# A change to a kernel

A Trainium2 kernel in raw Bass. Each change is traced through the code before it is run; then its result is given, and at the end why.

## The inputs

From the reference program:

~~~python
D_MODEL = 1024
BATCH = 1
SEQ = 512
DEPTH = 2
DEC_BATCH = 8
DEC_SEQ = 1
PAST_LEN = 1024
PAGE_SIZE = 128
N_EVEN = (DEPTH + 1) // 2
N_ODD = DEPTH // 2
FOX_HEADS = 8
FOX_HEAD_DIM = 64
FOX_DIM = FOX_HEADS * FOX_HEAD_DIM
Q_BLOCK = 128
CONV_CH = D_MODEL // 2
CONV_GROUPS = 8
CONV_WIDTH = 31
RET_HEADS = 4
RET_KEY_DIM = D_MODEL // RET_HEADS
RET_VAL_DIM = 2 * D_MODEL // RET_HEADS
RET_CHUNK = 128
FFN_HIDDEN = -(-8 * D_MODEL // (3 * 256)) * 256
EVEN_IN = 3 * FOX_DIM + FOX_HEADS + 2 * CONV_CH
ODD_IN = 2 * RET_HEADS * RET_KEY_DIM + 2 * RET_HEADS * RET_VAL_DIM
EPS = 1e-6
ROPE_BASE = 10000.0
kernel_name = 'fox_conformer_retnet_adaln_step'
~~~

The reference program's inputs, by name, type and shape:

~~~text
x_prompt: float32 [1, 512, 1024]
x_sample: float32 [8, 1, 1024]
cache_k: float32 [1, 80, 128, 8, 64]
cache_v: float32 [1, 80, 128, 8, 64]
cache_logf: float32 [1, 80, 128, 8]
state_conv: float32 [1, 8, 30, 512]
state_ret: float32 [1, 8, 4, 256, 512]
page_table: int32 [8, 8]
c_prompt: float32 [1, 1024]
c_sample: float32 [8, 1024]
ada_w: float32 [2, 1024, 6144]
ada_b: float32 [2, 6144]
norm_mix_g: float32 [2, 1024]
norm_ffn_g: float32 [2, 1024]
w_in_even: float32 [1, 1024, 2568]
b_forget: float32 [1, 8]
conv_w: float32 [1, 31, 512]
conv_b: float32 [1, 512]
conv_norm_g: float32 [1, 512]
conv_norm_b: float32 [1, 512]
w_out_even: float32 [1, 1024, 1024]
w_in_odd: float32 [1, 1024, 6144]
ret_norm_g: float32 [1, 2048]
w_out_odd: float32 [1, 2048, 1024]
w_ffn_gate: float32 [2, 1024, 2816]
w_ffn_up: float32 [2, 1024, 2816]
w_ffn_down: float32 [2, 2816, 1024]
final_norm_g: float32 [1024]
~~~

## The kernel

This version passes the check below. Parts that the changes do not touch are left out, as marked.

~~~python
import math
from contextlib import ExitStack
import concourse.bass as bass
import concourse.mybir as mybir
import numpy as np
P = 128
D = 1024
KD = D // P
L = 512
TB = L // P
NB = 8
T = NB + L
# ... lines 13 to 16 left out
PAGES = PAST // P
NPG = NB * PAGES
CW = 31
RH = 4
DK = 256
DV = 512
# ... lines 23 to 33 left out
C_KDEC = C_SIN + T
C_END = C_KDEC + TB * RH
N_IN_EVEN = 0
N_OUT_EVEN = 20
# ... lines 38 to 40 left out
HEAD_BLOCKS = 12
# ... lines 42 to 49 stand in the diff
        out.append((at, at + 2 * tiles))
# ... lines 51 to 54 left out
def state_at(h, q):
# ... lines 56 to 61 stand in the diff
    for layer in range(2):
        down = ffn_starts(layer)[2][1]
# ... lines 64 to 68 left out
V_ADAB = V_ROWS
# ... lines 70 to 76 stand in the diff
    jobs += norm(0) + [(("ada", g), "D") for g in range(ADA_FIRST)] + [(("flT", c), "A") for c in range(2)] + [("fl", "D")]
# ... lines 78 to 80 left out
    jobs += [(("ada", g), "D") for g in range(ADA_FIRST, ADA_ATT)]
# ... lines 82 to 86 left out
    for h in range(HEADS):
        if h + 1 < HEADS:
            jobs += [(("ckb", h + 1), "A")]
        for q in range(TB):
            jobs += [(("pt", h, q), "A")]
            if h + 1 < HEADS:
                jobs += [(("s", h + 1, q), "D")]
# ... lines 94 to 112 stand in the diff
            jobs += [(("rkn", h, tb), "A") for tb in range(TB)]
# ... lines 114 to 130 left out
        jobs = psum_jobs()
# ... lines 132 to 139 left out
    def bank(self, name):
        return self.index[name] % 4
# ... lines 142 to 149 left out
    def up(self, instruction, sem):
        instruction.then_inc(sem, 1)
        self.count[sem.name] = self.count.get(sem.name, 0) + 1
    def skip(self, sem, n):
        self.count[sem.name] = self.count.get(sem.name, 0) + n
    def own(self, sem, back=0):
# ... lines 156 to 158 left out
def build(nc, A):
# ... lines 160 to 162 left out
    jobs = Jobs()
    at = [(nc.sbuf_base + 63) // 64 * 64]
    def sb(name, shape, dtype=f32):
        t = nc.alloc_sbuf_tensor_at(name, shape, dtype, offset=at[0])
        at[0] += (math.prod(shape[1:]) * 4 + 31) // 32 * 32
        assert at[0] <= nc.sbuf_usable_end, (name, at[0])
        return t
    X = sb("X", [P, KD, T])
    con = sb("con", [P, C_END])
# ... lines 172 to 174 left out
    raw = sb("raw", [P, 4, KD, P])
# ... lines 176 to 181 left out
    cT = sb("cT", [P, KD, 9])
# ... lines 183 to 200 left out
    scratch_end = max(at[0], free_at + 10 * 512 * 4)
    at[0] = h_at
    xn = sb("xn", [P, TB, D])
    xsn = sb("xsn", [NB, D])
# ... lines 205 to 207 left out
    at[0] = scratch_end
# ... lines 209 to 220 left out
    at[0] = scratch_end
# ... lines 222 to 225 left out
    at[0] = scaled_at
    flt = sb("flt", [HEADS, T])
    at[0] = vt_at
# ... lines 229 to 231 left out
    at[0] = vt_at
    AT = sb("AT", [P, 4, T])
    at[0] = g_at
    CV = sb("CV", [P, 4, T])
    at[0] = gl_at
    CR = sb("CR", [8, T])
    back = sb("back", [8, 4 * P])
    at[0] = h_at
# ... lines 240 to 243 left out
    at[0] = h_at + NB * 512 * 4
    sq4 = sb("sq4", [P, 4, T])
    at[0] = free_at
    SS = sb("SS", [P, TB, 512])
    kp = sb("kp", [P, 4, 512])
    prod = sb("prod", [P, 2, 512])
    assert at[0] <= scratch_end
    at[0] = free_at
# ... lines 252 to 254 left out
    at[0] = h_at + NB * 512 * 4
    vp = sb("vp", [P, 8, 512])
    at[0] = gate_at
# ... lines 258 to 263 stand in the diff
    ckb = sb("ckb", [P, 2, L])
# ... lines 265 to 267 left out
    at[0] = us_at
    qsn = sb("qsn", [NB, 512])
    cum8 = sb("cum8", [HEADS, L])
    at[0] = even_end
# ... lines 272 to 277 left out
    at[0] = ko_at
    lg = sb("lg", [NPG, P * HEADS])
    vts = sb("vts", [P, 4, NB])
    at[0] = free_at
# ... lines 282 to 286 left out
    RVT = sb("RVT", [P, 4, T])
# ... lines 288 to 292 left out
    so = sb("so", [P, 2, DV])
# ... lines 294 to 300 left out
    at[0] = raw_at
    AD = sb("AD", [P, TB, L])
    at[0] = raw_at
    st_a = sb("st_a", [P, 2, 2, DV])
    at[0] = qkr_at
    st_q = sb("st_q", [P, 2, 2, DV])
    at[0] = rvn_at
    RSQ = sb("RSQ", [P, 4, T])
    at[0] = g_at
# ... lines 310 to 313 left out
    with ctx:
        def sem(name):
# ... lines 316 to 325 stand in the diff
        stage_stored = [sem(f"stage_stored{i}") for i in range(2)]
        out_done, v_stored = sem("out_done"), sem("v_stored")
        block_done, ada_used, job_done = sem("block_done"), sem("ada_used"), sem("job_done")
        ada_taken = sem("ada_taken")
# ... lines 330 to 332 left out
        emptied = {"A": sem("emptied_act"), "D": sem("emptied_dve")}
# ... lines 334 to 340 left out
        g_ready, dve_step, lf_dve = sem("g_ready"), sem("dve_step"), sem("lf_dve")
# ... lines 342 to 347 left out
        pair_dve = sem("pair_dve")
        pad_ready, p_ready, prod_ready = sem("pad_ready"), sem("p_ready"), sem("prod_ready")
# ... lines 350 to 355 left out
        cache_k = A["cache_k"][0].rearrange("n p h d -> n p (h d)")
        cache_v = A["cache_v"][0].rearrange("n p h d -> n p (h d)")
        def page(eng, g, cache, ring, j, arrived):
            n = eng.value_load(pt_row[0:1, ds(g, 1)], min_val=0, max_val=cache.shape[0] - 1)
            eng.dma_start(ring[:, j, :], cache[ds(n, 1), :, :].rearrange("o p n -> p (o n)")).then_inc(arrived[j], 16)
# ... lines 361 to 367 left out
        def wait_job(eng, name):
            eng.wait_ge(job_done, jobs.done(name))
        def wait_emptied(eng, name):
            e, n = jobs.emptied(name)
            eng.wait_ge(emptied[e], n)
# ... lines 373 to 386 left out
        L_OF = (0, 0, 1, 1)
        def raw_count(n, ada=False):
# ... lines 389 to 398 stand in the diff
            if h < RH - 1 or b < 2:
# ... lines 400 to 411 left out
        def _(pe):
            def open_job(name):
                i = jobs.index[name]
                if i >= 4:
                    pe.wait_ge(emptied[jobs.engine[i - 4]], jobs.nth[i - 4])
                return Jp[i % 4]
            def close(mm):
# ... lines 419 to 434 stand in the diff
                mm = turn(bank[:, k * 9:(k + 1) * 9], cn_silu[:, k * P:(k + 1) * P], 9)
# ... lines 436 to 438 left out
            turn(bank[:, 0:V_ROWS], rows_v[:], V_ROWS)
            turn(bank[:, V_ADAB:V_ADAB + N_ADA], rows_a[:], N_ADA)
# ... lines 441 to 446 left out
            def norm(i):
                pe.wait_ge(sq_used, (KD - 2) * (i + 1))
                banks = [open_job(("ss", i, c)) for c in range(2)]
                def mean(c, src, **kw):
                    return pe.matmul(banks[c][:, 0:CH], con[:, C_MEAN:C_MEAN + 1].broadcast_to((P, P)),
                                     src[:, c * CH:(c + 1) * CH], **kw)
                for c in range(2):
                    mean(c, sqa, start=True, stop=False)
# ... lines 455 to 460 stand in the diff
                if j == 0 and g >= 2:
                    pe.wait_ge(ada_taken, g - 1)
                pe.wait_ge(raw_loaded[j], raw_count(m, ada=True))
                for k in range(KD):
                    mm = pe.matmul(Gp[g % 2][0:9, 0, j * P:(j + 1) * P], cT[:, k, :], raw[:, j, k, :],
                                   start=k == 0, stop=k == KD - 1)
# ... lines 467 to 473 stand in the diff
            def ada_groups(first, end, begun=0):
                for g in range(first, end):
                    for j in range(4 if g >= first + begun else 0):
                        ada_block(4 * g + j)
                    if g > first:
                        ada_turn(g - 1)
                ada_turn(end - 1)
            wait_emptied(pe, "cT")
# ... lines 482 to 490 left out
            def first_pair(ready, before, n0, kt, hi, lo, base_a, base_d):
                for k in range(kt):
                    pe.wait_ge(ready, before + k + 1)
                    for j in range(2):
                        if k == 0:
                            slots_free(base_a, base_d - 1 + j)
                            pe.wait_ge(lo_ready, n0 + 1 + j)
# ... lines 498 to 507 left out
            def run(name, n0, bodies, kt, hi, lo, engine, first=None, between=None):
# ... lines 509 to 511 left out
                def body(i, js=range(4)):
                    for j in js:
                        pe.wait_ge(lo_ready, n0 + 4 * i + j + 1)
# ... lines 515 to 540 left out
            def forget_columns():
                wait_emptied(pe, ("flT", 1))
                bank = open_job("fl")
                for b in range(5):
                    c0 = 0 if b == 0 else NB + (b - 1) * P
# ... lines 546 to 627 left out
            for h in range(HEADS):
                if h + 1 < HEADS:
                    cum_rows(h + 1)
                for q in range(TB):
                    bank = open_job(("pt", h, q))
                    pe.wait_ge(p_ready, h * TB + q + 1)
                    for b in range(q + 1):
                        mm = turn(bank[:, b * P:(b + 1) * P], SS[:, q, b * P:(b + 1) * P])
                    close(mm)
# ... lines 637 to 643 stand in the diff
                bank = open_job(("o", h))
                wait_emptied(pe, ("pt", h, TB - 1))
                rows = slice(HD * (h % 2), HD * (h % 2) + HD)
                for b in range(TB):
# ... lines 648 to 654 stand in the diff
                mm = turn(bank[:, h * NPG:(h + 1) * NPG], lg[:].rearrange("g (t h) -> g t h", h=HEADS)[:, :, h], NPG)
# ... lines 656 to 658 left out
            pe.matmul(bank[:, :], con[:, C_TRI:C_TRI + P], LT[:].rearrange("p h b g -> p (h b g)"),
# ... lines 660 to 698 left out
            pe.wait_ge(g_ready, 5)
            wait_emptied(pe, ("o", HEADS - 1))
            run("out_even", N_OUT_EVEN, 2, KD, G_hi, G_lo, "D")
            def ffn(layer, i):
# ... lines 703 to 708 stand in the diff
            norm(2)
# ... lines 710 to 729 left out
            def values_of(h, b):
                bank = open_job(("vb", h, b))
                if b == 0:
                    wait_emptied(pe, ("rvs", h))
                close(pe.matmul(bank[:, :], con[0:NB, C_ID + b:C_ID + b + 1].broadcast_to((NB, P)), vsn[:],
                                start=True, stop=True))
            def query(h, b):
                bank = open_job(("so", h, b))
                pe.wait_ge(qs_ready, h + 1)
                pe.wait_ge(st_updated, h * NB + b + 1)
                for d in range(2):
                    mm = pe.matmul(bank[0:NB, :], qz[:, d, b * NB:(b + 1) * NB], state(h, b)[:, d, :],
                                   start=d == 0, stop=d == 1)
# ... lines 743 to 753 stand in the diff
                        over_features("rm", h - 1, (0, 1))
                    elif h > 0 and q == 1:
# ... lines 756 to 765 stand in the diff
                        bank = open_job(("rvn", h, b))
                        for e in range(4):
                            mm = turn(bank[:, e * P:(e + 1) * P], RVT[:, e, NB + b * P:NB + (b + 1) * P])
                        close(mm)
                    rows_of(("rvs", h), RVT)
# ... lines 771 to 808 left out
                if h in (2, RH):
                    pair = 0 if h == 2 else 1
                    pe.wait_ge(g_ready, 27 + 10 * (pair + 1))
# ... lines 812 to 826 left out
        def _(act):
            n = Tally(act)
            def f(out, in_, func, **kw):
                return nc.scalar.activation(out, in_, func, **kw)
# ... lines 831 to 844 left out
# ... lines 845 to 856 stand in the diff
# ... lines 857 to 859 left out
                    n.up(f(sq[:, k % 2, :], X[:, k, :], ACT.Square), sq_ready)
# ... lines 861 to 868 left out
            def split_hi(j, m, kt):
                act.wait_ge(raw_loaded[j], raw_count(m) if isinstance(m, int) else m[0])
                if not isinstance(m, int):
                    act.wait_ge(block_done, m[1])
                elif m >= 4:
                    act.wait_ge(block_done, m - 3)
                f(w_hi[:, j, 0:kt, :], raw[:, j, 0:kt, :], ACT.Copy).then_inc(hi_ready, 1)
# ... lines 876 to 884 left out
            def take_rows(g):
                act.wait_ge(ada_used, 4 * g + 4)
# ... lines 887 to 892 stand in the diff
            for g in range(ADA_FIRST):
                take_rows(g)
            for i in range(2):
                n.up(f(small[:, i, 0:1], one_col, ACT.Copy), slot_act)
# ... lines 897 to 952 left out
            for t in range(4):
                wait_emptied(act, ("cb", t, 1))
                if t >= 2:
                    act.wait_ge(g_ready, t - 1)
# ... lines 957 to 984 left out
            for h in range(HEADS):
# ... lines 986 to 989 left out
                for q in range(TB):
                    wait_job(act, ("pt", h, q))
                    n.up(f(PTS[:, 0:q + 1, q * P:(q + 1) * P],
                           Jp[jobs.bank(("pt", h, q))][:, 0:(q + 1) * P].rearrange("p (b c) -> p b c", c=P),
# ... lines 994 to 1001 stand in the diff
            ahead(N_OUT_EVEN)
            ahead(N_OUT_EVEN + 1)
            wait_job(act, "lt")
            n.up(f(LT[:].rearrange("p h b g -> p (h b g)"), Jp[jobs.bank("lt")][:, :], ACT.Copy), emptied["A"])
            wait_job(act, "cl")
            n.up(f(small[:, 2, :], Jp[jobs.bank("cl")][:, 0:64], ACT.Copy), emptied["A"])
# ... lines 1008 to 1010 left out
            def gates(layer):
                for t, ((_, kt), (n0, n1)) in enumerate(zip(THIRDS, ffn_starts(layer))):
                    base_a, base_d = runs[("gu", layer, t)]
                    g0 = G_FFN[layer] + sum(x for _, x in THIRDS[:t])
                    def body(i, n0=n0, base_d=base_d, g0=g0):
                        for j in range(4):
                            m = n0 + 4 * i + j + 2
                            jj = (j + 2) % 4
# ... lines 1019 to 1025 stand in the diff
                                f(halves(gate[:, j // 2, :]), slot(0), ACT.Silu).then_inc(slot_act, 1)
                            else:
                                act.wait_ge(slot_dve, base_d + 2 * i + j // 2 + 1)
                                f(G_hi[:, ds(2 * i + j // 2, 1), :].rearrange("p o n -> p (o n)"),
                                  full[:, j // 2, :], ACT.Copy).then_inc(ghi_ready, 1)
                    with act.Fori(0, kt // 2 - 1) as i:
# ... lines 1032 to 1038 left out
            for q in range(KD):
# ... lines 1040 to 1048 stand in the diff
                    wait_emptied(act, ("rm", h, 1))
                    for e in range(4):
                        n.up(f(RSQ[:, e, :], RVT[:, e, :], ACT.Square), ret_act)
                elif q == 3:
                    for e in range(4):
                        act.wait_ge(ret_gated, 4 * h + e + 1)
                        n.up(f(G_hi[:, 4 * (h % 2) + e, :], GS[:, e, :], ACT.Copy), ghi_ready)
# ... lines 1056 to 1058 left out
            def decay_state(h, b):
                act.wait_ge(st_loaded[st_slot(h, b)], 16 * st_load(h, b))
                n.up(f(state(h, b), state(h, b), ACT.Copy, scale=GAMMA[h]), st_scaled)
            for h in range(RH + 1):
                for q in range(HEAD_BLOCKS):
                    if h < RH:
                        m = head_start(h) + q
                        ahead(m + 2)
# ... lines 1067 to 1073 stand in the diff
                        src = slot(m)
                        if q == 8 and h > 0:
                            act.wait_ge(g_ready, 27 + 5 * (h - 1) + 4)
                        if q < 2:
                            o = f(halves(QK[:, q, :]), src, ACT.Copy)
                        elif q < 4:
                            o = f(halves(QK[:, q, :]), src, ACT.Copy, scale=DK ** -0.5)
                        elif q < 8:
                            o = f(halves(RVT[:, q - 4, :]), src, ACT.Copy)
                        else:
                            o = f(halves(GS[:, q - 8, :]), src, ACT.Silu)
# ... lines 1085 to 1092 stand in the diff
                    for q in range(KD):
# ... lines 1094 to 1100 left out
                for b in range(TB):
                    wait_job(act, ("rkn", h, b))
                    c0 = C_KDEC + b * RH + h
# ... lines 1104 to 1115 left out
                for e in range(4):
                    if h == RH - 1 and e < 2:
                        decay_state(h, e)
                    wait_job(act, ("ro", h, e))
# ... lines 1120 to 1137 left out
        def _(dve):
# ... lines 1139 to 1143 left out
            def bank_of(name):
                wait_job(dve, name)
                return Jp[jobs.bank(name)]
            def lo(m, j=None, kt=KD):
# ... lines 1148 to 1152 left out
                v.tensor_tensor(w_lo[:, j, 0:kt, :], raw[:, j, 0:kt, :], w_hi[:, j, 0:kt, :].bitcast(f32),
                                ALU.subtract).then_inc(lo_ready, 1)
# ... lines 1155 to 1164 stand in the diff
                bank = bank_of(("sc", g))
# ... lines 1166 to 1175 left out
            def modulate(i):
                layer, second = L_OF[i], i % 2
# ... lines 1178 to 1224 left out
            def ada_mod(g):
                n.up(v.tensor_tensor(mod[:, 4 * g:4 * g + 4, :],
                                     bank_of(("ada", g))[:, 0:36].rearrange("p (m c) -> p m c", c=9),
                                     vec[:, V_ADAB + 4 * g:V_ADAB + 4 * g + 4].unsqueeze(2).broadcast_to((P, 4, 9)),
                                     ALU.add), emptied["D"])
# ... lines 1230 to 1316 left out
            def dots(x):
                for g in range(2 * x, 2 * x + 2):
                    dve.wait_ge(prod_ready, g + 1)
# ... lines 1320 to 1324 left out
            for h in range(HEADS):
                for q in range(TB):
# ... lines 1327 to 1331 left out
                    if ada_turned(x) is not None:
                        ada_mod(ada_turned(x))
                    dots(x)
                rows_ = slice(HD * (h % 2), HD * (h % 2) + HD)
# ... lines 1336 to 1342 stand in the diff
            step(v.memset(EX[:, :, :, 0], 0.0))
            for g in range(1, 8):
                step(v.tensor_tensor(EX[:, :, :, g], EX[:, :, :, g - 1], LT[:, :, :, g - 1], ALU.add))
# ... lines 1346 to 1398 left out
            def ffn(layer, i):
# ... lines 1400 to 1402 left out
                for t, ((_, kt), (n0, n1)) in enumerate(zip(THIRDS, ffn_starts(layer))):
                    base_a, base_d = runs[("gu", layer, t)]
                    done = sum(x for _, x in THIRDS[:t])
                    def body(i, n0=n0, base_a=base_a, done=done):
                        for j in range(4):
# ... lines 1408 to 1412 left out
                            if j % 2 == 0:
                                dve.wait_ge(block_done, n0 + 4 * i + j + 2)
# ... lines 1415 to 1419 left out
                            else:
                                dve.wait_ge(ghi_ready, ghi0 + done + 2 * i + j // 2 + 1)
                                g = ds(2 * i + j // 2, 1)
                                minus_hi(G_lo[:, g, :].rearrange("p o n -> p (o n)"), full[:, j // 2, :],
                                         G_hi[:, g, :].rearrange("p o n -> p (o n)")).then_inc(g_ready, 1)
# ... lines 1425 to 1430 stand in the diff
                        lo(n1 + q + 2)
                        update(q, n1 + q, mod_at(layer, 5))
# ... lines 1433 to 1435 left out
            cos, sin = con[:, C_COS:C_COS + T], con[:, C_SIN:C_SIN + T]
            def rope(x):
                a, b = QK[:, x, :], QK[:, x + 1, :]
                for out, c, s, op in ((x, cos, sin, ALU.subtract), (x + 1, sin, cos, ALU.add)):
                    v.tensor_tensor(QKR[:, out, :], a, c, ALU.mult)
# ... lines 1441 to 1451 stand in the diff
                        n.up(v.tensor_tensor(RVT[:, :, cols], RVT[:, :, cols],
                                             bank[:, 0:CH].unsqueeze(1).broadcast_to((P, 4, CH)), ALU.subtract),
                             emptied["D"])
                elif q == 1:
                    dve.wait_ge(ret_act, 5 * h + 2)
                    n.up(v.tensor_tensor(RSQ[:, 0, :], RSQ[:, 0, :], RSQ[:, 1, :], ALU.add), pair_dve)
                    for c in range(2):
                        n.up(v.tensor_scalar(rsd[:, c * CH:(c + 1) * CH], bank_of(("rv", h, c))[:, 0:CH], EPS, None,
                                             ALU.add), emptied["D"])
                    n.own(emptied["D"])
                    n.up(v.reciprocal(rsd[:], rsd[:]), ret_dve)
                elif q == 2:
                    dve.wait_ge(ret_act, 5 * h + 5)
                    for e in range(4):
                        g = V_RG + 4 * h + e
                        n.up(v.scalar_tensor_tensor(RVT[:, e, :], RVT[:, e, :], vec[:, g:g + 1], rsd[:],
                                                    ALU.mult, ALU.mult), dve_step)
                    for e in range(4):
                        n.own(dve_step, back=3 - e)
                        n.up(v.tensor_tensor(GS[:, e, :], RVT[:, e, :], GS[:, e, :], ALU.mult), ret_gated)
                elif q == 3:
                    for e in range(4):
                        dve.wait_ge(ghi_ready, 26 + 4 * h + e + 1)
                        n.up(minus_hi(G_lo[:, 4 * (h % 2) + e, :], GS[:, e, :], G_hi[:, 4 * (h % 2) + e, :]), g_ready)
            def new_state(h, b):
                if b >= 1 and h < RH - 1:
                    add_row(h, b - 1)
                dve.wait_ge(st_scaled, h * NB + b + 1)
                bank = bank_of(("vb", h, b))
                for d in range(2):
# ... lines 1482 to 1489 stand in the diff
                    n.up(v.tensor_copy(osum[:], bank[0:NB, :]), emptied["D"])
                else:
                    n.own(emptied["D"])
                    n.up(v.tensor_tensor(osum[:], osum[:], bank[0:NB, :], ALU.add), emptied["D"])
# ... lines 1494 to 1507 left out
            def gate_rows(h):
# ... lines 1509 to 1518 left out
                n.up(minus_hi(G_lo[:, tiles, 0:NB], gs_s[:], G_hi[:, tiles, 0:NB]), g_ready)
            step(v.memset(qz[:], 0.0))
            for h in range(RH + 1):
# ... lines 1522 to 1534 stand in the diff
                    n.own(st_updated)
# ... lines 1536 to 1548 left out
                if h < RH:
                    n.own(g_ready)
# ... lines 1551 to 1558 stand in the diff
                        spare_states_left(dve)
                    for q in range(KD):
                        lo(n0 + q + 2)
                        update(q, n0 + q, mod_at(1, 2))
# ... lines 1563 to 1571 left out
        def _(pool):
# ... lines 1573 to 1610 left out
            for h in range(HEADS):
                for q in range(TB):
# ... lines 1613 to 1615 left out
                    for g in range(2 * x, 2 * x + 2):
                        pool.wait_ge(k_page[g % 4], 16 * (g // 4 + 1))
# ... lines 1618 to 1621 left out
                        v.tensor_tensor(prod[:, g % 2, :], kp[:, g % 4, :], QB[:, g // 8, :], ALU.mult).then_inc(prod_ready, 1)
# ... lines 1623 to 1627 left out
                                 bass.IndirectOffsetOnAxis(pt_col[:, 0:1], 0)).then_inc(lg_loaded, 16)
# ... lines 1629 to 1634 stand in the diff
            for b in range(2):
                load_state(0, b)
            for h in range(RH):
                if h == RH - 1:
# ... lines 1639 to 1642 left out
                    wait_job(pool, ("ro", h, 3))
                    load_state(h, 4)
                    load_state(h, 5)
                wait_emptied(pool, ("ro", h, 3))
# ... lines 1647 to 1649 left out
                for b in range(NB):
# ... lines 1651 to 1661 left out
                    wait_job(pool, ("so", h, b))
                    load_state(*nxt)
            spare_states_left(pool)
            sum_squares(3)
# ... lines 1666 to 1676 stand in the diff
                return w[k0 * P:(k0 + kt) * P, ds(c0, P)].rearrange("(k p) m -> p k m", p=P)
            def load(j, src, kt=KD):
                sp.dma_start(raw[:, j, 0:kt, :], src).then_inc(raw_loaded[j], 16)
            def load_ada(m, layer, c0):
                load(m % 4, columns(A["ada_w"][layer], 0, KD, c0))
            for m in range(4 * ADA_FIRST):
                if m >= 4:
                    sp.wait_ge(ada_used, m - 3)
                load_ada(m, 0, m * P)
            def load_n(n, w, k0, c0, kt=KD):
# ... lines 1687 to 1693 stand in the diff
            w = A["w_in_even"][0]
# ... lines 1695 to 1700 stand in the diff
                else:
                    sp.wait_ge(ada_used, m - 3)
                load_ada(m, 0, m * P)
            for m in range(4 * ADA_ATT, 4 * ADA_ATT + 4):
                sp.wait_ge(ada_used, m - 3)
                load_ada(m, 0, m * P)
            sp.wait_ge(pages_loaded, 32)
# ... lines 1708 to 1726 stand in the diff
                wg, wu, wd = A["w_ffn_gate"][layer], A["w_ffn_up"][layer], A["w_ffn_down"][layer]
                for (k0, kt), (n0, n1) in zip(THIRDS, ffn_starts(layer)):
                    with sp.Fori(0, kt // 2) as i:
                        for j in range(4):
                            sp.wait_ge(lo_ready, n0 + 4 * i + j - 3)
                            load(j, columns(wu if j % 2 else wg, 0, KD, (k0 + j // 2) * P + 2 * P * i))
                    with sp.Fori(0, 2) as i:
# ... lines 1734 to 1739 stand in the diff
                cols = ([h * DK + P * j for j in range(2)] + [D + h * DK + P * j for j in range(2)]
# ... lines 1741 to 1743 left out
                if h >= 1:
                    wait_emptied(sp, ("ra", h - 1, TB - 1))
                sp.dma_start(dec[:], A["decay"][h]).then_inc(dec_loaded, 16)
# ... lines 1747 to 1750 left out
            for f in range(2):
                cols = slice(f * 512, (f + 1) * 512)
                for b in range(TB):
                    wait_emptied(sp, ("y", b, f))
                    store(sp, A["y_prompt"][0, b * P:(b + 1) * P, cols], yo[:, 5 * f + b, :])
                wait_emptied(sp, ("ys", f))
                store(sp, A["y_sample"][:, 0, cols], yo[0:NB, 5 * f + TB, :])
            for s in {s.name: s for s in outs}.values():
                sp.wait_ge(s, 16 * sum(o.name == s.name for o in outs))
# ... lines 1760 to 1805 left out
~~~

## The check

Each version is built for the chip and then run in the instruction-level simulator with its race detector on. The run must end, and the outputs must be finite and agree with the reference within bounds. A version can fail by a data race, a semaphore race, a deadlock, NaN or inf, wrong values, a read of memory that it has not written, or a refusal by the build. The simulator fills memory that was never written with NaN and refuses most reads of bytes that still belong to an earlier tile.

## Change 1, to the kernel above

~~~diff
--- before.py
+++ after.py
@@ -42,8 +42,15 @@
 N_ADA = 96
 ADA_FIRST = 4
 ADA_ATT = 8
+ADA_NORM = 20
+def ada_by(x):
+    return 4 * ADA_ATT + 3 * (x + 1) // 2
+def ada_rows_at(x):
+    return ada_by(x) // 4 - 1 if ada_by(x) // 4 > ada_by(x - 1) // 4 else None
 def ada_turned(x):
-    return ADA_ATT + x // 2 - 1 if x % 2 == 0 and x > 0 else None
+    return ada_rows_at(x - 1) if x > 0 else None
+def ada_norm_groups(i):
+    return range(ADA_NORM + 2 * (i - 1), ADA_NORM + 2 * i) if i in (1, 2) else ()
 def ffn_starts(layer):
     at, out = N_FFN[layer], []
     for _, tiles in THIRDS:
@@ -56,6 +63,10 @@
     if h == RH:
         return q + 2 if q < NB - 2 else None
     return q - 4 if h > 0 and q >= 4 else None
+def query_at(h, q):
+    if h == RH:
+        return q + 1 if 1 <= q < NB - 1 else None
+    return state_at(h, q)
 def out_start(pair):
     return head_start(2 + pair) + HEAD_BLOCKS
 def k_tiles(n):
@@ -70,7 +81,7 @@
 V_CW = V_ADAB + N_ADA
 V_END = V_CW + CW * 4
 def psum_jobs():
-    jobs = [("xs", "D")] + [(("xT", k), "D") for k in range(KD)]
+    jobs = [(("xT", k), "D") for k in range(KD)] + [("xs", "D")]
     jobs += [("cT", "D"), ("vec", "D"), (("sc", 0), "D"), (("sc", 1), "D")]
     def norm(i):
         return [(("ss", i, 0), "D"), (("ss", i, 1), "D")]
@@ -94,19 +105,24 @@
             if ada_turned(h * TB + q) is not None:
                 jobs += [(("ada", ada_turned(h * TB + q)), "D")]
         jobs += [(("o", h), "D")]
-    jobs += [(("ada", N_ADA // 4 - 1), "D")]
+    jobs += [(("ada", ADA_NORM - 1), "D")]
     jobs += [("lt", "A"), ("cc", "D"), ("cl", "A"), ("sn", "D")]
     jobs += [("mt", "D"), ("mb", "D"), ("dn", "D"), ("ov", "D")]
-    jobs += norm(1) + norm(2)
+    for i in (1, 2):
+        jobs += norm(i) + [(("adr", g), "A") for g in ada_norm_groups(i)]
+        jobs += [(("ada", g), "D") for g in ada_norm_groups(i)]
     for h in range(RH + 1):
         for q in range(HEAD_BLOCKS):
+            b = state_at(h, q)
+            if b is not None:
+                jobs += [(("vb", h - 1, b), "D")]
+            b = query_at(h, q)
+            if b is not None:
+                jobs += [(("so", h - 1, b), "D")]
             if h > 0 and q == 0:
                 jobs += [(("rm", h - 1, c), "D") for c in range(2)]
             if h > 0 and q == 1:
                 jobs += [(("rv", h - 1, c), "D") for c in range(2)]
-            b = state_at(h, q)
-            if b is not None:
-                jobs += [(("vb", h - 1, b), "D"), (("so", h - 1, b), "D")]
         if h < RH:
             jobs += [(("rvn", h, tb), "A") for tb in range(TB)]
             jobs += [(("rvs", h), "A")]
@@ -258,6 +274,9 @@
     rows_early = sb("rows_early", [9, 2, 512])
     at[0] = vt_at
     rows_late = sb("rows_late", [9, 2, 512])
+    at[0] = scratch_end
+    spare = sb("spare", [P, 8, KD, P])
+    rows_norm = sb("rows_norm", [9, 2, 512])
     at[0] = h_at
     vm = sb("vm", [HEADS, 2, 512])
     at[0] = up_at
@@ -316,10 +335,12 @@
             return ctx.enter_context(nc.semaphore(name))
         Gp = [ctx.enter_context(nc.psum_tensor(f"product{i}", [P, 2, 512], f32)) for i in range(2)]
         Jp = [ctx.enter_context(nc.psum_tensor(f"job{i}", [P, 512], f32)) for i in range(4)]
+        ident_loaded, xn_loaded = sem("ident_loaded"), [sem(f"xn_loaded{i}") for i in range(2)]
         x_loaded, rows_loaded, pages_loaded = sem("x_loaded"), sem("rows_loaded"), sem("pages_loaded")
         raw_loaded = [sem(f"raw_loaded{i}") for i in range(4)]
         k_page = [sem(f"k_page{i}") for i in range(4)]
         v_page = [sem(f"v_page{i}") for i in range(8)]
+        spare_loaded = sem("spare_loaded")
         lg_loaded, dec_loaded = sem("lg_loaded"), sem("dec_loaded")
         st_loaded = [sem(f"st_loaded{i}") for i in range(6)]
         st_stored = [sem(f"st_stored{i}") for i in range(6)]
@@ -389,10 +410,10 @@
             if ada:
                 before = 0 if n < 4 * ADA_FIRST else N_OUT_EVEN
             else:
-                before = 4 * ADA_FIRST if n < N_OUT_EVEN else N_ADA
+                before = 4 * ADA_FIRST if n < N_OUT_EVEN else 4 * ADA_NORM
             return 16 * ((n + before) // 4 + 1)
         def ada_rows(g):
-            return (rows_early if g < ADA_ATT else rows_late)[:, g % 2, :]
+            return (rows_early if g < ADA_ATT else rows_late if g < ADA_NORM else rows_norm)[:, g % 2, :]
         def st_slot(h, b):
             return b % 2 if h < RH - 1 or b >= 6 else b
         def st_load(h, b):
@@ -419,16 +440,19 @@
                 mm.then_inc(job_done, 1)
             def turn(out, src, n=P):
                 return pe.transpose(out, src, ident[0:n, 0:n])
-            pe.wait_ge(x_loaded, 80)
-            bank = open_job("xs")
+            pe.wait_ge(ident_loaded, 16)
             for k in range(KD):
-                mm = turn(bank[:, k * NB:(k + 1) * NB], xsn[:, k * P:(k + 1) * P], NB)
-            close(mm)
-            for k in range(KD):
+                if k % 4 == 0:
+                    pe.wait_ge(xn_loaded[k // 4], 16)
                 bank = open_job(("xT", k))
                 for b in range(TB):
                     mm = turn(bank[:, b * P:(b + 1) * P], xn[:, b, k * P:(k + 1) * P])
                 close(mm)
+            bank = open_job("xs")
+            pe.wait_ge(x_loaded, 64)
+            for k in range(KD):
+                mm = turn(bank[:, k * NB:(k + 1) * NB], xsn[:, k * P:(k + 1) * P], NB)
+            close(mm)
             bank = open_job("cT")
             pe.wait_ge(c_silu, 1)
             for k in range(KD):
@@ -455,6 +479,18 @@
                 pe.wait_ge(sq_ready, KD * (i + 1))
                 for c in range(2):
                     close(mean(c, sq[:, 1, :], start=False, stop=True))
+                for g in ada_norm_groups(i):
+                    bank = open_job(("adr", g))
+                    for j in range(4):
+                        b = 4 * (g % 2) + j
+                        pe.wait_ge(spare_loaded, 16 * (8 * i - 8 + b + 1))
+                        for k in range(KD):
+                            mm = pe.matmul(bank[0:9, j * P:(j + 1) * P], cT[:, k, :], spare[:, b, k, :],
+                                           start=k == 0, stop=k == KD - 1)
+                    close(mm)
+            def norm_turns(i):
+                for g in ada_norm_groups(i):
+                    ada_turn(g)
             norm(0)
             def ada_block(m):
                 g, j = m // 4, m % 4
@@ -467,7 +503,10 @@
                 mm.then_inc(ada_used, 1)
             def ada_turn(g):
                 bank = open_job(("ada", g))
-                pe.wait_ge(ada_taken, g + 1)
+                if g < ADA_NORM:
+                    pe.wait_ge(ada_taken, g + 1)
+                else:
+                    wait_emptied(pe, ("adr", g))
                 for j in range(4):
                     mm = turn(bank[:, j * 9:(j + 1) * 9], ada_rows(g)[:, j * P:(j + 1) * P], 9)
                 close(mm)
@@ -637,7 +676,7 @@
                     if h + 1 < HEADS:
                         scores(h + 1, q)
                     x = h * TB + q
-                    for m in range(4 * ADA_ATT + 2 * x, 4 * ADA_ATT + 2 * x + 2):
+                    for m in range(ada_by(x - 1), ada_by(x)):
                         ada_block(m)
                     if ada_turned(x) is not None:
                         ada_turn(ada_turned(x))
@@ -648,7 +687,7 @@
                     mm = pe.matmul(bank[rows, b * P:L], VN[:, b, h * HD:(h + 1) * HD], PTS[:, b, b * P:L],
                                    start=b == 0, stop=b == TB - 1)
                 close(mm)
-            ada_turn(N_ADA // 4 - 1)
+            ada_turn(ADA_NORM - 1)
             bank = open_job("lt")
             pe.wait_ge(lg_loaded, 16)
             for h in range(HEADS):
@@ -703,6 +742,8 @@
                 norm(i)
                 for t, ((_, kt), (n0, n1)) in enumerate(zip(THIRDS, ffn_starts(layer))):
                     run(("gu", layer, t), n0, kt // 2, KD, H_hi, H_lo, "gu", first=(h_ready, KD * i) if t == 0 else None)
+                    if t == 0:
+                        norm_turns(i)
                     run(("dn", layer, t), n1, 2, kt, G_hi, G_lo, "D",
                         first=(g_ready, G_FFN[layer] + sum(x for _, x in THIRDS[:t])))
             ffn(0, 1)
@@ -743,11 +784,12 @@
                 close(mm)
             for h in range(RH + 1):
                 for q in range(HEAD_BLOCKS):
-                    b = state_at(h, q)
+                    if state_at(h, q) is not None:
+                        values_of(h - 1, state_at(h, q))
                     if h < RH:
-                        if b is not None:
-                            values_of(h - 1, b)
                         head_block(h, q)
+                    if query_at(h, q) is not None:
+                        query(h - 1, query_at(h, q))
                     if h > 0 and q == 0:
                         pe.wait_ge(pair_pool, 2 * h - 1)
                         pe.wait_ge(pair_dve, 2 * h - 1)
@@ -756,10 +798,8 @@
                         pe.wait_ge(pair_pool, 2 * h)
                         pe.wait_ge(pair_dve, 2 * h)
                         over_features("rv", h - 1, (0, 2))
-                    if b is not None:
-                        if h == RH:
-                            values_of(h - 1, b)
-                        query(h - 1, b)
+                if h == 0:
+                    norm_turns(2)
                 if h < RH:
                     pe.wait_ge(slot_act, runs[("head", h)][0] + HEAD_BLOCKS)
                     for b in range(TB):
@@ -845,12 +885,12 @@
             for dst, src in rows:
                 act.dma_start(dst, src).then_inc(rows_loaded, 16)
             store(act, A["conv_sample"][0, :, 0:CW - 2, :], A["state_conv"][0, :, 1:CW - 1, :])
-            act.wait_ge(x_loaded, 80)
+            act.wait_ge(x_loaded, 64)
             n.up(f(cn_silu[:], cn[:], ACT.Silu), c_silu)
             def squares(i):
                 for k in range(KD):
                     if i == 0:
-                        wait_emptied(act, ("xT", k))
+                        wait_emptied(act, "xs")
                     else:
                         act.wait_ge(x_ready, X_BEFORE[i] + k + 1)
                     if k >= 2:
@@ -887,6 +927,10 @@
                 if g >= 2:
                     wait_job(act, ("ada", g - 2))
                 n.up(f(ada_rows(g), Gp[g % 2][0:9, 0, :], ACT.Copy), ada_taken)
+            def take_norm_rows(i):
+                for g in ada_norm_groups(i):
+                    wait_job(act, ("adr", g))
+                    n.up(f(ada_rows(g), Jp[jobs.bank(("adr", g))][0:9, :], ACT.Copy), emptied["A"])
             squares(0)
             act.wait_ge(rows_loaded, 16 * N_ROW_LOADS)
             n.up(f(wf_hi[:], wf[:], ACT.Copy), lf_act)
@@ -994,8 +1038,15 @@
                            ACT.Copy), emptied["A"])
                     if h + 1 < HEADS:
                         exps(h + 1, q)
-                    if q % 2:
-                        take_rows(ADA_ATT + (h * TB + q) // 2)
+                    x = h * TB + q
+                    if ada_rows_at(x) is not None:
+                        take_rows(ada_rows_at(x))
+                    for m in range(ada_by(x - 2) + 4 if x else ada_by(-1) + 4, min(ada_by(x - 1) + 4, 4 * ADA_NORM)):
+                        act.wait_ge(ada_used, m - 3)
+                        layer, c0 = m // 48, m % 48 * P
+                        act.dma_start(raw[:, m % 4, :, :],
+                                      A["ada_w"][layer][:, c0:c0 + P].rearrange("(k p) m -> p k m", p=P)
+                                      ).then_inc(raw_loaded[m % 4], 16)
                 wait_job(act, ("o", h))
                 rows_ = slice(HD * (h % 2), HD * (h % 2) + HD)
                 n.up(f(G_hi[rows_, h // 2, NB:T], Jp[jobs.bank(("o", h))][rows_, :], ACT.Copy), ohi_ready)
@@ -1019,7 +1070,7 @@
                             if isinstance(i, int):
                                 ahead(m)
                             else:
-                                split_hi(jj, (16 * (n0 // 4 + N_ADA // 4 + 1 + (j + 2) // 4) + 16 * i, m - 3), KD)
+                                split_hi(jj, (16 * (n0 // 4 + ADA_NORM + 1 + (j + 2) // 4) + 16 * i, m - 3), KD)
                             if j % 2 == 0:
                                 act.wait_ge(block_done, n0 + 4 * i + j + 1)
                                 act.wait_ge(slot_dve, base_d + 2 * i + j // 2 - 1)
@@ -1040,9 +1091,11 @@
                 ahead(N_OUT_EVEN + q + 2)
             squares(1)
             modulate(1)
+            take_norm_rows(1)
             gates(0)
             squares(2)
             modulate(2)
+            take_norm_rows(2)
             sto = [0, 0]
             def tail(h, q):
                 if q == 0:
@@ -1067,7 +1120,7 @@
                     if h > 0 and q == 2:
                         act.wait_ge(ret_dve, h)
                         n.up(f(rsd[:], rsd[:], ACT.Sqrt), ret_act)
-                    if h < RH and state_at(h, q) is not None:
+                    if state_at(h, q) is not None:
                         decay_state(h - 1, state_at(h, q))
                     if h < RH:
                         product_done(m)
@@ -1085,8 +1138,6 @@
                         n.up(o, slot_act)
                     if h > 0:
                         tail(h - 1, q)
-                    if h == RH and state_at(h, q) is not None:
-                        decay_state(h - 1, state_at(h, q))
                 if h == RH:
                     root_rows(h - 1)
                 if h == RH:
@@ -1155,10 +1206,10 @@
             def minus_hi(out, whole, hi):
                 return v.tensor_tensor(out, whole, hi.bitcast(f32), ALU.subtract)
             n.up(v.memset(full_s[:, 0, 0:1], 0.0), slot_dve)
+            for k in range(KD):
+                n.up(v.tensor_copy(X[:, k, NB:T], bank_of(("xT", k))[:, :]), emptied["D"])
             bank = bank_of("xs")
             n.up(v.tensor_copy(X[:, :, 0:NB], bank[:, 0:KD * NB].rearrange("p (k b) -> p k b", b=NB)), emptied["D"])
-            for k in range(KD):
-                n.up(v.tensor_copy(X[:, k, NB:T], bank_of(("xT", k))[:, :]), emptied["D"])
             n.up(v.tensor_copy(cT[:].rearrange("p k b -> p (k b)"), bank_of("cT")[:, 0:KD * 9]), emptied["D"])
             n.up(v.tensor_copy(vec[:], bank_of("vec")[:, 0:V_END]), emptied["D"])
             for g in range(2):
@@ -1336,7 +1387,7 @@
                 dve.wait_ge(ohi_ready, h + 1)
                 n.up(minus_hi(G_lo[rows_, h // 2, NB:T], bank_of(("o", h))[rows_, :], G_hi[rows_, h // 2, NB:T]),
                      emptied["D"])
-            ada_mod(N_ADA // 4 - 1)
+            ada_mod(ADA_NORM - 1)
             lo(N_OUT_EVEN)
             lo(N_OUT_EVEN + 1)
             wait_emptied(dve, "lt")
@@ -1425,6 +1476,9 @@
                     with dve.Fori(0, kt // 2 - 1) as i_:
                         body(i_)
                     body(kt // 2 - 1)
+                    if t == 0:
+                        for g in ada_norm_groups(i):
+                            ada_mod(g)
                     n.skip(slot_dve, kt)
                     n.skip(g_ready, kt)
                     for q in range(KD):
@@ -1441,11 +1495,12 @@
                     step(v.tensor_tensor(rsd[:], b, s, ALU.mult))
                     n.up(v.tensor_tensor(QKR[:, out, :], QKR[:, out, :], rsd[:], op), rope_ready)
                     n.own(rope_ready)
+            def pair_sum(h):
+                wait_emptied(dve, ("ro", h, 1))
+                wait_job(dve, ("ro", h, 3))
+                n.up(v.tensor_tensor(RSQ[:, 0, :], RVT[:, 0, :], RVT[:, 1, :], ALU.add), pair_dve)
             def tail(h, q):
                 if q == 0:
-                    wait_emptied(dve, ("ro", h, 1))
-                    wait_job(dve, ("ro", h, 3))
-                    n.up(v.tensor_tensor(RSQ[:, 0, :], RVT[:, 0, :], RVT[:, 1, :], ALU.add), pair_dve)
                     for c in range(2):
                         cols = slice(c * CH, (c + 1) * CH)
                         bank = bank_of(("rm", h, c))
@@ -1482,8 +1537,6 @@
                     s = state(h, b)[:, d, :]
                     n.up(v.scalar_tensor_tensor(s, bank[:, :], kq_s[:, 2 + d, b:b + 1], s, ALU.mult, ALU.add),
                          (emptied["D"], st_updated)[d])
-                if h == RH - 1:
-                    add_row(h, b)
             def add_row(h, b):
                 bank = bank_of(("so", h, b))
                 if b == 0:
@@ -1522,13 +1575,22 @@
                 for q in range(HEAD_BLOCKS):
                     if h < RH:
                         lo(head_start(h) + q + 2)
-                    if h > 0:
+                    if h > 0 and q == 0:
+                        pair_sum(h - 1)
+                    if h < RH and h > 0:
                         tail(h - 1, q)
                     if state_at(h, q) is not None:
                         new_state(h - 1, state_at(h, q))
+                    if h == RH:
+                        if query_at(h, q) is not None:
+                            add_row(h - 1, query_at(h, q))
+                        tail(h - 1, q)
                     if h < RH and q in (4, 6):
                         dve.wait_ge(slot_act, runs[("head", h)][0] + q - 2)
                         rope(q - 4)
+                if h == 0:
+                    for g in ada_norm_groups(2):
+                        ada_mod(g)
                 if h > 0:
                     norm_rows(h - 1)
                 if h < RH:
@@ -1551,8 +1613,9 @@
                     dve.wait_ge(slot_act, runs[("head", h)][0] + HEAD_BLOCKS)
                     step(v.tensor_copy(gs_s[:], GS[:, :, 0:NB]))
                 if h == RH - 1:
-                    new_state(h, 0)
-                    new_state(h, 1)
+                    for b in range(2):
+                        new_state(h, b)
+                        add_row(h, b)
                 if h in (2, RH):
                     n0 = out_start(0 if h == 2 else 1)
                     if h == RH:
@@ -1629,6 +1692,7 @@
             sum_squares(1)
             sum_squares(2)
             pool.wait_ge(h_ready, KD * 3)
+            wait_job(pool, ("ada", N_ADA // 4 - 1))
             def load_state(h, b):
                 pool.dma_start(state(h, b), A["state_ret"][0, b, h].rearrange("(d p) e -> p d e", p=P)
                                ).then_inc(st_loaded[st_slot(h, b)], 16)
@@ -1666,11 +1730,13 @@
             sum_squares(4)
         @block.sync
         def _(sp):
-            sp.dma_start(con[:], A["consts"]).then_inc(x_loaded, 16)
-            sp.dma_start(xn[:], A["x_prompt"][0].rearrange("(b p) d -> p b d", p=P)).then_inc(x_loaded, 16)
+            sp.dma_start(con[:, 0:P], A["consts"][:, 0:P]).then_inc(ident_loaded, 16)
+            sp.dma_start(xn[:, :, 0:512], A["x_prompt"][0][:, 0:512].rearrange("(b p) d -> p b d", p=P)).then_inc(xn_loaded[0], 16)
+            sp.dma_start(xn[:, :, 512:D], A["x_prompt"][0][:, 512:D].rearrange("(b p) d -> p b d", p=P)).then_inc(xn_loaded[1], 16)
             sp.dma_start(xsn[:], A["x_sample"][:, 0, :]).then_inc(x_loaded, 16)
             sp.dma_start(cn[0:1, :], A["c_prompt"]).then_inc(x_loaded, 16)
             sp.dma_start(cn[1:9, :], A["c_sample"]).then_inc(x_loaded, 16)
+            sp.dma_start(con[:, P:], A["consts"][:, P:]).then_inc(x_loaded, 16)
             sp.dma_start(pt_row[:], A["page_table"].rearrange("b g -> (b g)").rearrange("(o n) -> o n", o=1)).then_inc(pages_loaded, 16)
             sp.dma_start(pt_col[:], A["page_table"].rearrange("b g -> (b g)").rearrange("(n o) -> n o", o=1)).then_inc(pages_loaded, 16)
             def columns(w, k0, kt, c0):
@@ -1687,7 +1753,7 @@
                 if n < 4:
                     sp.wait_ge(ada_used, 4 * ADA_FIRST + n - 3)
                 elif N_OUT_EVEN <= n < N_OUT_EVEN + 4:
-                    sp.wait_ge(ada_used, N_ADA + n - N_OUT_EVEN - 3)
+                    sp.wait_ge(ada_used, 4 * ADA_NORM + n - N_OUT_EVEN - 3)
                 else:
                     sp.wait_ge(lo_ready, n - 3)
                 load(n % 4, columns(w, k0, kt, c0), kt)
@@ -1695,6 +1761,10 @@
             for n, c0 in enumerate([1544 + P * j for j in range(4)] + [2056 + P * j for j in range(4)]
                                    + [P * j for j in range(12)]):
                 load_n(n, w, 0, c0)
+            def load_spare(i):
+                for b in range(8):
+                    c0 = (4 * ADA_NORM + 8 * (i - 1) + b - 48) * P
+                    sp.dma_start(spare[:, b, :, :], columns(A["ada_w"][1], 0, KD, c0)).then_inc(spare_loaded, 16)
             for m in range(4 * ADA_FIRST, 4 * ADA_ATT):
                 if m < 4 * ADA_FIRST + 4:
                     sp.wait_ge(lo_ready, N_OUT_EVEN + m - 4 * ADA_FIRST - 3)
@@ -1708,19 +1778,17 @@
             sp.wait_ge(g_ready, 4)
             for j in range(4):
                 page(sp, j, cache_k, kp, j, k_page)
-            in_layer0 = N_ADA // 8 - ADA_ATT
-            for layer, first, end in ((0, 1, in_layer0), (1, in_layer0, NPG // 4)):
-                with sp.Fori(first, end) as i:
-                    for j in range(4):
-                        sp.wait_ge(ada_used, 4 * ADA_ATT + 4 * i + j - 3)
-                        load(j, columns(A["ada_w"][layer], 0, KD, (4 * ADA_ATT - 48 * layer + j) * P + i * 512))
-                        sp.wait_ge(prod_ready, 4 * i + j - 3)
-                        page(sp, 4 * i + j, cache_k, kp, j, k_page)
+            with sp.Fori(1, NPG // 4) as i:
+                for j in range(4):
+                    sp.wait_ge(prod_ready, 4 * i + j - 3)
+                    page(sp, 4 * i + j, cache_k, kp, j, k_page)
             for j in range(4):
                 load_n(N_OUT_EVEN + j, A["w_out_even"][0], 0, P * j)
             sp.wait_ge(v_stored, 16 * TB)
             wait_job(sp, ("o", HEADS - 1))
             value_pages(sp, 0)
+            sp.wait_ge(g_ready, 5)
+            load_spare(1)
             for j in range(4, 8):
                 load_n(N_OUT_EVEN + j, A["w_out_even"][0], 0, P * j)
             def ffn(layer):
@@ -1734,6 +1802,9 @@
                         for j in range(4):
                             sp.wait_ge(lo_ready, n1 + 4 * i + j - 3)
                             load(j, columns(wd, k0, kt, 4 * P * i + j * P), kt)
+                    if layer == 0 and k0 == 0:
+                        wait_job(sp, ("adr", ADA_NORM + 1))
+                        load_spare(2)
             ffn(0)
             w = A["w_in_odd"][0]
             for h in range(RH):
~~~

### Trace

1. The diff, in order.
- Helpers: `ADA_NORM = 20`, `ada_by`, `ada_rows_at`, `ada_turned`, `ada_norm_groups`, `query_at`.
- `psum_jobs`: `xs` moves behind `xT`; `adr`/`ada` jobs for groups 20 to 23 follow norms 1 and 2; `vb`, `so`, `rm` and `rv` are reordered.
- SBUF: `spare` [128,8,8,128] and `rows_norm` at `scratch_end`.
- Semaphores: `ident_loaded`, `xn_loaded[2]`, `spare_loaded`. `x_loaded` goes from 80 to 64.
- `raw_count`, `ada_rows` and `split_hi` use 20 groups instead of 24.
- PE: startup order, `adr` matmuls from `spare`, turns, block schedule, last-head queries.
- ACT: wait on `xs`, `take_norm_rows`, `raw` loads on its own queue, decay placement.
- DVE: copy order, `ada_mod` places, `pair_sum`, `add_row` placement.
- Pool: a wait for job `("ada", 23)` before states load.
- SP: split input loads, `load_spare`, no ada loads in the page loop, new thresholds.

2. Startup. Is 64 the right total? `x_loaded` now counts `xsn`, two `cn` pieces and `con[:, P:]`: 4 × 16 = 64. The two `xn` halves have a semaphore each, and `xT` k=0 and k=4 wait for them. PE, ACT and DVE agree that `xs` follows the eight `xT`. `squares(0)` waits on `xs`, whose emptying comes after all `xT` copies on DVE. That `ident` lies in columns 0:128 rests on lines left out, as do any Pool waits on `x_loaded`.

3. Block schedule. `ada_by(-1)=32`, `ada_by(0)=33`, `ada_by(1)=35`, `ada_by(2)=36`, `ada_by(31)=80`. Rows of group 8 are taken at x=2 and turned at x=3. Rows of 19 are taken at x=31 and turned by `ada_turn(ADA_NORM - 1)`. Group 18 is complete at `ada_by(28)=32+43=75`? Its end is block 76, reached at `ada_by(29)=77`, so its turn is at x=30. No group is skipped.

4. ACT loads of `raw`. At x=0 the range is 36..36, empty. At x=1 it is m=36, waiting `ada_used >= 33`, which block 32 at x=0 supplies. At x=16, `ada_by(14)=54` and `ada_by(15)=56` give m=58, 59. At x=30, `ada_by(28)+4=79` to 80 gives m=79; x=31 is empty. PE at x needs blocks below `ada_by(x)`, at most 3 above `ada_by(x-2)`, while ACT has loaded up to `ada_by(x-2)+4` by iteration x-1. No cycle closes here. Each reload of slot m%4 waits for block m-4, so one transfer per `raw_loaded[j]` is outstanding.

5. Do the counts on `raw_loaded` survive? For n=20, `before` is 80: 16 × (100//4+1) = 416. Slot 0 gets 20 ada loads, 5 even-input loads and this one: 26 × 16 = 416. SP waits `ada_used >= 77 + j`, the block that last used slot j. The `split_hi` change removes the same 4 loads per slot. These agree.

6. `adr` jobs. PE opens ss, ss, adr20, adr21, then turns ada20 and ada21 after the first gate/up run. ACT empties `adr` after `modulate(1)` and before `gates(0)`; DVE takes `ada` after the first gate/up body, before the down updates. The job list has that order. The four groups of one `adr` bank run one after the other, so each `start` clearing the bank's bits destroys no open sum. `rows_norm[g%2]` is rewritten for 22 only after job adr22, which PE issues after turn 20. Closed by `close(mm)` order, since TensorE matmuls complete in program order.

7. Are the bytes of `spare` there when read? SP executes
`for b in range(8): ... sp.dma_start(spare[:, b, :, :], ...).then_inc(spare_loaded, 16)`
with no wait between the eight. All eight can be in flight, each 512 KiB, all on one semaphore. PE waits
`pe.wait_ge(spare_loaded, 16 * (8 * i - 8 + b + 1))`
that is 16, 32, ..., 128 for i=1. The first wait, 16, is meant for transfer b=0. The Trainium skill's DMA page says that a transfer's +16 is made of separate increments from up to 16 engines that finish independently, and that with two DMAs in flight on one semaphore the wait for 16·(k+1) can pass before DMA k has landed.

8. A concrete mix: 15 engines finish b=0, engine 15 lags, and engine 0 posts its +1 for b=1. The count is 16, a wait for 16 taken by itself would pass, and engine 15's share of `spare[:, 0]` may be stale. Could another wait order it? PE's preceding `sq_ready` wait concerns squares in X, and `cT` is older still; neither names `spare_loaded`. SP's `g_ready >= 5` is a wait before the transfers, not after them. Same-queue issue gives no completion order by the same page. Of the `spare_loaded` waits taken by themselves, only the wait at 128, for b=7, covers its whole batch, and the first seven reads precede it.

9. Is this already the pattern of the kernel? `raw_loaded`, `k_page`, `v_page` and `st_loaded` are arrays by slot. `x_loaded >= 64`, `pages_loaded >= 32` and `v_stored >= 16*TB` wait for totals. `spare_loaded` is the printed case that waits for partial counts of overlapping transfers.

10. Second batch. `load_spare(2)` waits for job `("adr", 21)`, so all reads of batch 1 are over and 128 had been reached. Its waits 144 to 256 have the same form, later. Reuse of `spare` itself is ordered, and Pool's wait for `("ada", 23)` holds the states back from its bytes. Other tenants of `scratch_end` are in left-out lines, and the space total cannot be formed.

11. Last head. `query_at(4,q)` gives b=2..7 at q=1..6; `state_at` gives 2..7 at q=0..5. Jobs at q=0: vb2, rm, rm; q=1: vb3, so2, rv, rv. PE does values, query, then `over_features`; DVE does `new_state`, `add_row`, `tail`. Same order. `st_updated` for b=2 precedes query 2. For `RH - 1`, b=0 and 1 get `new_state` and `add_row` alternately as before. Closed.

12. Weighing. Counts, job orders and the new schedule close. The one fault suspected is `spare_loaded`: PE's wait for 16 in `norm(1)`, taken by itself, can be met by increments of different transfers. The stale read of `spare` would be its consequence, so a detector should name the semaphore first. It would be harmless if same-queue transfers were taken as completing in order, which the skill denies. The forecast is a semaphore race at the first `adr` group.

Verdict before the run: it fails with a semaphore race (chance of passing: 22 in 100).

### Result

The version passed the check.

## Why change 1 passed

A near version deadlocked:

~~~text
DeadlockException: Deadlock detected!
simulate(): machine quiescent with 26 timeline(s) still parked — deadlock:
  core 0 I-11276: parked on SemWait { wait: SyncWait { sync_type: semaphore, id: 141, ant_name: Some("block_done"), wait_mode: sem_ge_imm, wait_value: Some(45), wait_reg: None }, receive_overhead_ns: 8 }
  core 0 I-13698: parked on SemWait { wait: SyncWait { sync_type: semaphore, id: 143, ant_name: Some("job_done"), wait_mode: sem_ge_imm, wait_value: Some(172), wait_reg: None }, receive_overhead_ns: 7 }
[cut]
~~~

From that version to this one:

~~~diff
--- before.py
+++ after.py
@@ -504,5 +504,8 @@
             def ada_turn(g):
                 bank = open_job(("ada", g))
-                pe.wait_ge(ada_taken, g + 1)
+                if g < ADA_NORM:
+                    pe.wait_ge(ada_taken, g + 1)
+                else:
+                    wait_emptied(pe, ("adr", g))
                 for j in range(4):
                     mm = turn(bank[:, j * 9:(j + 1) * 9], ada_rows(g)[:, j * P:(j + 1) * P], 9)
@@ -1690,5 +1693,5 @@
             sum_squares(2)
             pool.wait_ge(h_ready, KD * 3)
-            wait_job(pool, ("adr", N_ADA // 4 - 1))
+            wait_job(pool, ("ada", N_ADA // 4 - 1))
             def load_state(h, b):
                 pool.dma_start(state(h, b), A["state_ret"][0, b, h].rearrange("(d p) e -> p d e", p=P)
~~~

The easiest place to break was `ada_turn`, which served groups 20 to 23 before too, but is now called for them from `norm_turns`, with rows that another path copies. Rows of groups 0 to 19 are copied by `take_rows`, which raises `ada_taken` once each, so it ends at 20. Rows of 20 to 23 are copied by `take_norm_rows`, whose copy raises `emptied["A"]`. The near version kept `pe.wait_ge(ada_taken, g + 1)` for every group: `ada_turn(20)` then needs 21, which nothing supplies.

PE would stop in `norm_turns(1)`, before the first down run and every later job. The printed waits, `block_done` for 45 and `job_done` for 172, are likely followers of that stop; the message is cut and names neither an `ada_taken` wait nor the engines.

The version that passed branches on `g < ADA_NORM` and otherwise uses `wait_emptied(pe, ("adr", g))`, met after the copy of that group's rows. ACT does this in `take_norm_rows(1)` before `gates(0)`, so no cycle arises. The rule, that a wait needs a count somebody supplies, comes from the code.

The other differing line makes Pool wait for `("ada", 23)`, the turn that reads the last `rows_norm` rows, rather than for `("adr", 23)`. What it protects depends on addresses left out; an early state load over `rows_norm` is not run.

The trace in hindsight. Steps 7, 8 and 12 turned the page's warning about partial counts into a forecast for the checker. `sp.dma_start(spare[:, b, :, :], ...).then_inc(spare_loaded, 16)` runs eight times on one semaphore, and PE waits for 16, 32 and so on. The DMA page of the Trainium skill says such partial counts can pass early. The race detector reported nothing. The pass does not clear the chip: the version was not run there. The trace did not follow SP's later loads of blocks 24 to 27 behind `load_spare(1)`, which PE's `lo_ready` waits in `run("out_even", ...)` already cover before `norm(1)`.

Step 6 missed the real risk. It followed the turns of 20 and 21 through the job order but never quoted the wait inside `ada_turn`. Counting `n.up(..., ada_taken)` against the `emptied["A"]` of `take_norm_rows` would have shown that `ada_taken` tops out at 20, below what the old wait asks of groups 20 to 23, and why the new branch is needed. It also left the place of `norm_turns(2)` unchecked. The recounted block schedule and thresholds of steps 3 to 5 hold.

To carry over. When a helper is reused for items produced by another path, count which semaphore that path raises and compare its final value with each wait in the helper. Report partial waits on a semaphore shared by DMAs in flight as a hazard from the skill, unless the waiting engine already knows the full count of a later transfer on the same queue and the same SDMA engines.
